# A change to a kernel

A Trainium2 kernel in Tile for eight cores. Each change is traced through the code before it is run; then its result is given, and at the end why.

## The inputs

From the reference program:

~~~python
D_MODEL = 1024
BATCH = 1
SEQ = 256
DEPTH = 2
N_EVEN = (DEPTH + 1) // 2
N_ODD = DEPTH // 2
EPS = 1e-6
CONV_W = 3
HG_HEADS = 4
HG_DK = 128
HG_DV = 128
HG_WIDTH = HG_HEADS * HG_DK
HG_CHUNK = 64
SC_WIDTH = D_MODEL - HG_WIDTH
SC_GROUPS = 8
AB_SIZES = (HG_WIDTH,) * 4 + (SC_WIDTH,) * 3
AB_IN = sum(AB_SIZES)
NSA_HEADS = 16
NSA_KV = 4
NSA_HPG = NSA_HEADS // NSA_KV
NSA_DH = D_MODEL // NSA_HEADS
CMP_LEN = 32
CMP_STRIDE = 16
CMP_HIDDEN = 256
SEL_BLOCK = 64
SEL_TOPN = 16
WINDOW = 512
NSA_QB = 64
NSA_SIZES = (NSA_HEADS * NSA_DH, 3 * NSA_HEADS) + (NSA_KV * NSA_DH,) * 6
NSA_IN = sum(NSA_SIZES)
REL_BUCKETS = 32
REL_MAX_DIST = 1024
D_FF = 2816
kernel_name = 'hybrid_hgrn2_shortconv_nsa_convffn_adaln'
_drawn_inputs = setup_float32
def setup_float32(seed: int = 0) -> dict:
    key = jax.random.key(0)
    keys = iter(jax.random.split(key, 40))
    def nrm(shape, scale):
        return jax.random.normal(next(keys), shape, jnp.float32) * scale
    D = D_MODEL
    return {
        'x': nrm((BATCH, SEQ, D), 1.0),
        'c': nrm((BATCH, D), 1.0),
        'mod_w': nrm((DEPTH, D, 6 * D), 0.5 * D ** -0.5),
        'mod_b': nrm((DEPTH, 6 * D), 0.02),
        'norm_mix_g': 1.0 + nrm((DEPTH, D), 0.02),
        'norm_ffn_g': 1.0 + nrm((DEPTH, D), 0.02),
        'ab_w_in': nrm((N_EVEN, D, AB_IN), D ** -0.5),
        'ab_w_out': nrm((N_EVEN, HG_WIDTH + SC_WIDTH, D), (HG_WIDTH + SC_WIDTH) ** -0.5),
        'hgrn_lb_logits': nrm((N_EVEN + 1, HG_WIDTH), 0.1),
        'hgrn_onorm_g': 1.0 + nrm((N_EVEN, HG_DV), 0.02),
        'sconv_w': nrm((N_EVEN, CONV_W, SC_WIDTH), CONV_W ** -0.5),
        'nsa_w_in': nrm((N_ODD, D, NSA_IN), D ** -0.5),
        'nsa_w_out': nrm((N_ODD, NSA_HEADS * NSA_DH, D), (NSA_HEADS * NSA_DH) ** -0.5),
        'nsa_cmp_pos_k': nrm((N_ODD, CMP_LEN, NSA_DH), 0.02),
        'nsa_cmp_pos_v': nrm((N_ODD, CMP_LEN, NSA_DH), 0.02),
        'nsa_cmp_w1_k': nrm((N_ODD, CMP_LEN * NSA_DH, CMP_HIDDEN), (CMP_LEN * NSA_DH) ** -0.5),
        'nsa_cmp_w2_k': nrm((N_ODD, CMP_HIDDEN, NSA_DH), CMP_HIDDEN ** -0.5),
        'nsa_cmp_w1_v': nrm((N_ODD, CMP_LEN * NSA_DH, CMP_HIDDEN), (CMP_LEN * NSA_DH) ** -0.5),
        'nsa_cmp_w2_v': nrm((N_ODD, CMP_HIDDEN, NSA_DH), CMP_HIDDEN ** -0.5),
        'rel_bias': nrm((REL_BUCKETS, NSA_HEADS), 0.5),
        'ffn_w_up': nrm((DEPTH, D, 2 * D_FF), D ** -0.5),
        'ffn_conv_w': nrm((DEPTH, CONV_W, D_FF), CONV_W ** -0.5),
        'ffn_w_down': nrm((DEPTH, D_FF, D), D_FF ** -0.5),
        'final_norm_g': 1.0 + nrm((D,), 0.02),
    }
def setup_float32(seed=0):
    import zlib
    import numpy as np
    out = dict(_drawn_inputs(seed))
    spreads = {}
    factors = {'norm_mix_g': 5.046,
     'norm_ffn_g': 28.279,
     'hgrn_lb_logits': 4.025,
     'hgrn_onorm_g': 64.0,
     'nsa_cmp_pos_k': 200.0,
     'nsa_cmp_pos_v': 200.0,
     'nsa_cmp_w1_k': 56.801,
     'nsa_cmp_w2_k': 58.605,
     'final_norm_g': 24.775,
     'nsa_cmp_w1_v': 14.307,
     'rel_bias': 64.0,
     'nsa_w_in': 3.348,
     'nsa_w_out': 3.095,
     'nsa_cmp_w2_v': 3.914}
    for name, (base, spread) in spreads.items():
        noise = np.random.default_rng([zlib.crc32(name.encode()), seed]).standard_normal(out[name].shape)
        drawn = base * np.exp(spread * noise) if base else spread * noise
        out[name] = jnp.asarray(drawn.astype(out[name].dtype))
    for name, factor in factors.items():
        out[name] = (out[name] * factor).astype(out[name].dtype)
    return out
def setup_inputs():
    return {k: jnp.asarray(v).astype(jnp.bfloat16) for k, v in setup_float32(0).items()}
~~~

## The kernel

This version passes the check below. Parts that the changes do not touch are left out, as marked.

~~~python
import contextlib
import math
import ml_dtypes
import numpy as np
import concourse.bass as bass
from concourse import mybir
F32 = mybir.dt.float32
BF = mybir.dt.bfloat16
A = mybir.ActivationFunctionType
OP = mybir.AluOpType
AX = mybir.AxisListType
GROUP = [list(range(8))]
ALL = ("core_a", "core_b", "hbm")
HEAD = ("core_a", "core_b")
NEG = -1.0e30
EPS = 1e-6
HG = 8
XH = 262
def input_shard_spec():
    return {
        "c": (None, ALL),
        "mod_w": (None, ALL, None),
# ... lines 23 to 31 left out
def rel_bucket(n):
    n = np.maximum(n, 0)
    big = 16 + (
        np.log(np.maximum(n, 16).astype(np.float32) / np.float32(16)).astype(np.float32)
        / np.float32(math.log(64.0)) * np.float32(16)
    ).astype(np.int32)
    return np.where(n < 16, n, np.minimum(big, 31))
def onehot(dist):
    out = np.zeros((33,) + dist.shape, np.float32)
    idx = np.where(dist >= 0, rel_bucket(dist), 32)
    np.put_along_axis(out, idx[None], 1.0, axis=0)
    return out
# ... lines 44 to 60 left out
def kernel(tc, ins, outs):
    with tc.manual_schedule():
        build(tc, ins, outs)
def build(tc, ins, outs):
# ... lines 65 to 76 left out
    ) as pp, tc.tile_pool(name="dr", bufs=1, space=bass.MemoryType.DRAM) as dr:
        def T(name, shape, dt=F32):
            return sb.tile(list(shape), dt, name=name)
        def TS(name, shape, dt, tag, nbytes):
            base = sb.tile([128, nbytes // 2], BF, name=name, tag=tag)
            n = int(np.prod(shape[1:]))
            ap = base[0 : shape[0], 0 : n * (2 if dt == F32 else 1)]
            if dt == F32:
                ap = ap.bitcast(F32)
            names = "abcd"[: len(shape) - 1]
            if len(names) > 1:
                ap = ap.rearrange(f"p ({' '.join(names)}) -> p {' '.join(names)}", **dict(zip(names, shape[1:])))
            return ap
        cnt = [0]
        def W(shape, dt=F32, tag=None):
            cnt[0] += 1
            return wk.tile(list(shape), dt, name=f"w{cnt[0]}", tag=tag or f"{dt}{shape}")
        def PS(dt=F32):
            cnt[0] += 1
            return pp.tile([128, 512] if dt == F32 else [128, 1024], dt, name=f"p{cnt[0]}", tag="ps")
        def gate(load, after):
            if after is not None:
                tc.add_manual_dep(
                    load.ins,
                    after.ins.name,
                    mybir.DependencyInfo(mybir.DependencyClass.Sync, mybir.DependencyReason.DATA),
                    reason="pace",
                )
            return load
# ... lines 106 to 119 left out
        def load_mod(l, part, after=None):
            o, n = ((0, 2048), (2048, 4096))[part]
            modw[l, part] = sb.tile([128, n], BF, name=f"modw{l}{part}", tag=f"modw{part}")
            for i in range(0, n, 2048):
                gate(
                    sy.dma_start(out=modw[l, part][:, i : i + 2048], in_=ins["mod_w"][l][:, o + i : o + i + 2048]), after
                )
# ... lines 127 to 133 left out
        AS = T("AS", [128, 8, 16])
# ... lines 135 to 138 left out
        def small_loads():
            sy.dma_start(
                out=rows2[0:12, :],
                in_=ins["mod_b"][:].rearrange("l (c n) -> (l c) n", n=1024)[:, bass.ds(spid * 128, 128)],
            )
            sy.dma_start(out=rows2[12:14, :], in_=ins["norm_mix_g"][:, bass.ds(spid * 128, 128)])
            sy.dma_start(out=rows2[17:19, :], in_=ins["hgrn_lb_logits"][:])
            sy.dma_start(out=rows2[20:23, :], in_=ins["sconv_w"][0])
            sy.dma_start(out=rows2[14:16, :], in_=ins["norm_ffn_g"][:])
            sy.dma_start(out=rows2[16:17, :], in_=ins["final_norm_g"][:].unsqueeze(0))
            sy.dma_start(out=pars[:], in_=par_d[bass.ds(spar, 1)].rearrange("a p c -> (a p) c"))
            sy.dma_start(out=ogb[:], in_=ins["hgrn_onorm_g"][:].to_broadcast([128, 128]))
# ... lines 151 to 157 left out
        def load_ab(i, after=None, ks=slice(0, 8)):
            gate(sy.dma_start(out=abw[:, i, ks], in_=aw[:, ks, bass.ds(i * 512 + shead * 128, 128)]), after)
# ... lines 160 to 164 left out
        abo = sb.tile([128, 2, 1024], BF, name="abo", tag="ow")
# ... lines 166 to 196 left out
        FT = [(0, 128), (128, 128), (256, 96)]
        def load_up(l, after=None, part=(0, 1)):
            if 0 in part:
                upw[l] = sb.tile([128, 2, 8, 352], BF, name=f"upw{l}", tag="upw")
            uw = ins["ffn_w_up"][l].rearrange("(k p) n -> p k n", p=128)
            for i in part:
                gate(sy.dma_start(out=upw[l][:, i], in_=uw[:, :, bass.ds(i * 2816 + spid * 352, 352)]), after)
        def load_down(l, after=None, part=(2, 0, 1)):
            if 2 in part:
                dnw[l] = sb.tile([128, 3, 1024], BF, name=f"dnw{l}", tag="dnw")
            for j in part:
                o, n = FT[j]
                gate(sy.dma_start(out=dnw[l][0:n, j], in_=ins["ffn_w_down"][l][o : o + n, :]), after)
# ... lines 210 to 214 left out
        U = [T(f"U{j}", [128, 64 >> j, 4]) for j in range(7)]
# ... lines 216 to 230 left out
        VB, VMG, VFG, VFIN, VLB, VON, VSC = 0, 12, 14, 16, 17, 19, 20
        mods = T("mods", [128, 12])
        def mod_mm(l, part):
            n = (2, 4)[part]
            p = PS()
            for S_ in range(8):
                for a_ in range(n):
                    o = 2 * (S_ * n + a_)
                    c_ = a_ * 1024 + S_ * 128
                    pe.matmul(p[:, o : o + 2], lhsT=modw[l, part][:, c_ : c_ + 128], rhs=chl[:], start=True, stop=True)
            return p
        def mod_red(l, part, p):
            n = (2, 4)[part]
            mp = T(f"mp{l}{part}", [128, 8, n])
            v.tensor_reduce(
                mp[:].rearrange("p s n -> p (s n)"), p[:, 0 : 16 * n].rearrange("p (i c) -> p i c", c=2), AX.X, OP.add
            )
            return mp
        def mod_send(l, part, p, blk, dst, mp=None):
            mp = mp or mod_red(l, part, p)
            cc = blk[0]
            inc = cc.remote_dma_broadcast_einops(dst[:], mp[:], remote_sem=cc.sems[0], rearrange="R p S f -> S p R f")
            return lambda: cc.wait_inc(cc.sems[0], inc, acquire=[dst[:]])
        def mod_sum(l, part, src):
            n = (2, 4)[part]
            i = 6 * l + 2 * part
            t = W([128, n], tag="modt")
            v.tensor_reduce(t[:], src[:].rearrange("p r n -> p n r"), AX.X, OP.add)
            v.tensor_tensor(mods[:, i : i + n], t[:], vec[:, VB + i : VB + i + n], OP.add)
        def scale_cols(dst, sci, gcol):
            v.scalar_tensor_tensor(dst, mods[:, sci : sci + 1], 1.0, vec[:, gcol : gcol + 1], OP.add, OP.mult)
        pw = PS()
        def warm_x(n):
            for i in range(n):
                pe.matmul(pw[:], lhsT=xt[:, 0, 0:128], rhs=xt[:, 0, 0:512], start=True, stop=True)
        pe.matmul(pw[0:1, 0:1], lhsT=mean[:], rhs=mean[:], start=True, stop=True)
        warm_x(5)
        ss = T("ss", [128, 3])
        rt = W([128, 2])
        dg = T("dg", [128, 2, 2, 128], BF)
        sq = W([128, 1024], BF, tag="sqx")
        def sumsq(sl, j, o, on_act):
            if on_act:
                sc.activation(sq[:, sl], xt[:, j, sl], A.Square, scale=1.0 / 32.0, accum_out=ss[:, o : o + 1])
            else:
                v.tensor_tensor_reduce(
                    sq[:, sl], xt[:, j, sl], xt[:, j, sl], 1.0 / 1024.0, EPS, OP.mult, OP.add, ss[:, o : o + 1]
                )
        def diag(j):
            js = slice(j, j + 1)
            gp.tensor_tensor(rt[:, js], ss[:, js], mhalf[:, js], OP.pow)
            v.tensor_scalar(dg[:, j, 0], identb, rt[:, js], None, OP.mult)
            v.scalar_tensor_tensor(dg[:, j, 1], identb, rt[:, js], dg[:, j, 0], OP.mult, OP.subtract)
        sumsq(slice(0, 512), 0, 0, False)
        sumsq(slice(512, 1024), 0, 2, True)
        v.tensor_tensor(ss[:, 0:1], ss[:, 0:1], ss[:, 2:3], OP.add)
        diag(0)
        v.tensor_copy(identf[:], identb)
# ... lines 289 to 298 left out
        v.tensor_reduce(
            as0[:].rearrange("p (a s) -> p s a", a=2), p[:, 0:32].rearrange("p (s a c) -> p s a c", a=2, c=2), AX.X, OP.add
        )
        last = v.tensor_tensor(as0[:], as0[:], b8[:], OP.add)
        inc = cas.remote_dma_broadcast_einops(AS[:], as0[:], remote_sem=cas.sems[0], repeat="R p f -> S p R f")
        loads0(last)
        sumsq(slice(0, 512), 1, 1, False)
        sumsq(slice(512, 1024), 1, 2, True)
        v.tensor_tensor(ss[:, 1:2], ss[:, 1:2], ss[:, 2:3], OP.add)
        diag(1)
        px = [PS() for _ in range(4)]
        def px_mm(k, j):
            for hl in range(2):
                pe.matmul(
                    px[k // 2][:, k % 2 * 256 + j * 128 : k % 2 * 256 + j * 128 + 128],
                    lhsT=xt[:, j, k * 128 : k * 128 + 128],
                    rhs=dg[:, j, hl],
                    start=hl == 0,
                    stop=hl == 1,
                )
# ... lines 319 to 321 left out
        gp.memset(warm_src[:], 1.0)
        cas.wait_inc(cas.sems[0], inc, acquire=[AS[:]])
        opened.close()
        shf = T("shf", [128, 16])
        v.tensor_reduce(shf[:], AS[:].rearrange("p r n -> p n r"), AX.X, OP.add)
        v.tensor_tensor(shf[:, 8:16], shf[:, 8:16], gcol[:], OP.mult)
        g0 = sb.tile([128, 8, 2 * XH], BF, name="g0", tag="gg")
        hi0 = g0[:, :, 2:258]
        lo0 = g0[:, :, 260:516]
        for hl in range(2):
            gp.memset(g0[:, :, 258 * hl : 258 * hl + 2], 0.0)
        def own(k, hl, a, b):
            return g0[:, k, bass.ds(epar * 128 + (258 * hl + a), b - a)]
        for k in range(8):
            xf = sb.tile([128, 256], F32, name=f"xf{k}", tag=f"xf{k % 4}")
            sc.activation(
                xf[:], px[k // 2][:, k % 2 * 256 : k % 2 * 256 + 256], A.Identity, scale=shf[:, 8 + k : 9 + k], bias=shf[:, k : k + 1]
            )
            v.tensor_copy(hi0[:, k], xf[:])
            (gp if k in (1, 3, 5) else v).tensor_tensor(lo0[:, k], xf[:], hi0[:, k], OP.subtract)
        def block(outs, sems, stream):
            stack = contextlib.ExitStack()
            cc = stack.enter_context(tc.collective(replica_groups=GROUP, shared_outs=outs, sems=sems, stream=stream))
            return cc, stack
        def send_pair(name, g, mk, x, a, sh, warms, blk, s0, middle=None):
            cc, stack = blk
            nx = g.shape[3]
            nh = (nx - 2) // 130
            warm(warms[0])
            sends = []
            for hh in range(2):
                mk(hh)
                if hh == 0:
                    for h_ in range(2):
                        send = sb.tile([128, XH], BF, name=f"{name}s{h_}", tag=f"gs{h_}")[:, 0:nx]
                        sv = send[:, 0 : nx - 2].rearrange("p (h n) -> p h n", h=nh)
                        gp.memset(sv[:, :, 129:130], 0.0)
                        gp.tensor_copy(sv[:, 0, 128:129], sh)
                        if nh == 2:
                            gp.tensor_tensor(sv[:, 1, 128:129], sh, sv[:, 0, 128:129], OP.subtract)
                        sends.append((send, sv))
                send, sv = sends[hh]
                xh = x[:, hh * 128 : hh * 128 + 128]
                sq = W([128, 128], tag="sq")
                sc.mul(sv[:, 0, 0:128], xh, a)
                v.tensor_tensor(sq[:], xh, xh, OP.mult)
                p = PS()
                pe.matmul(p[:, 0:1], lhsT=sq[:], rhs=mean[:], start=True, stop=True)
                if nh == 2:
                    v.scalar_tensor_tensor(sv[:, 1, 0:128], xh, a, sv[:, 0, 0:128], OP.mult, OP.subtract)
                v.tensor_scalar(send[:, nx - 2 : nx].bitcast(F32), p[:, 0:1], EPS / 8, None, OP.add)
                inc = cc.remote_dma_broadcast_einops(
                    g[:, hh].bitcast(F32), send.bitcast(F32), remote_sem=cc.sems[s0 + hh], repeat="R p f -> S p R f"
                )
                if middle and hh == 0:
                    middle()
                warm(warms[1 + hh])
            sent = gp.memset(probe[:], 0.0)
            for hh in range(2):
                cc.wait_inc(cc.sems[s0 + hh], inc, acquire=[g[:, hh]])
            stack.close()
            return sent
        def rstd_half(g, hh, rt):
            ms = W([128, 1], tag="ms")
            v.tensor_reduce(ms[:], g[:, hh, :, g.shape[3] - 2 : g.shape[3]].bitcast(F32).rearrange("p r j -> p j r"), AX.X, OP.add)
            gp.tensor_tensor(rt[:, hh : hh + 1], ms[:], mhalf[:, 0:1], OP.pow)
        def rstd_rows(rt, hh, dst):
            p2 = PS()
            pe.matmul(
                p2[:, 0:128], lhsT=rt[:, hh : hh + 1].to_broadcast([128, 128]), rhs=identf[:], start=True, stop=True
            )
            sc.copy(dst, p2[:, 0:128])
        def xr(g, hh, k, hl, a, b):
            return g[:, hh, k, hl * 130 + a : hl * 130 + b]
        def proj(p, wfn, rfn, hls, at=None):
            n = 8 * hls
            i = 0
            for hl in range(hls):
                for k in range(8):
                    if at and i == at[0]:
                        at[1]()
                    pe.matmul(p, lhsT=wfn(k), rhs=rfn(k, hl), start=i == 0, stop=i == n - 1)
                    i += 1
        def proj_tok(p, wfn, lfn, hls):
            n = 8 * hls
            i = 0
            for hl in range(hls):
                for k in range(8):
                    pe.matmul(p, lhsT=lfn(k, hl), rhs=wfn(k), start=i == 0, stop=i == n - 1)
                    i += 1
        yr = TS("yr", [128, 8, 128], F32, "rcv0", 4096)
        gf0 = sb.tile([128, 2, 8, XH], BF, name="gf0", tag="gf")
        m0r = T("m0r", [128, 8, 4])
        blk = block([m0r[:], yr, gf0[:]], 4, "x")
        def a2a(r_, produce, blk, between=None):
            cc, _ = blk
            send = produce()
            inc = cc.remote_dma_broadcast_einops(r_, send, remote_sem=cc.sems[1], rearrange="R p S f -> S p R f")
            if between:
                between()
            cc.wait_inc(cc.sems[1], inc, acquire=[r_])
        probe = T("probe", [128, 1], BF)
        def warm(n):
            p = PS()
            for i in range(n):
                pe.matmul(p[:], lhsT=identb, rhs=warm_src[:], start=True, stop=True)
# ... lines 428 to 470 left out
        def fill(n):
            for o, l_, r_, i in fillers[:n]:
                pe.matmul(o, lhsT=l_, rhs=r_, start=i == 0, stop=i == 15)
            del fillers[:n]
# ... lines 475 to 478 left out
        )
        att = TS("att", [128, 3, 8, 128], F32, "att", 12288)
        KL, QL = att[:, 0], att[:, 1]
        sc.activation(KL[:, 0], z[:, 128:256], A.Identity, scale=lbc[:, 2:3], bias=lbc[:, 1:2])
# ... lines 483 to 497 left out
        def level(j, k_, q_):
            lvp[j] = PS()
            pe.matmul(lvp[j][:, 0:128], lhsT=k_, rhs=q_, start=True, stop=True)
        def merge(j):
            v.copy_predicated(am[:], lvm[:, j].bitcast(mybir.dt.uint16), lvp.pop(j)[:, 0:128])
# ... lines 503 to 513 left out
            def blocks(ap):
                return ap.rearrange("p (b two h) -> p b two h", two=2, h=h)
# ... lines 516 to 538 left out
        at = T("at", [128, 128])
# ... lines 540 to 549 left out
        sq = W([128, 128], tag="sq128")
        ms = W([128, 1], tag="oms")
        sc.activation(sq[:], po[:, 0:128], A.Square, accum_out=ms[:])
        u = W([128, 130], tag="u130")
        v.tensor_tensor(u[:], psv[:, 0:130], gcs[:], OP.mult)
        v.tensor_scalar(ms[:], ms[:], 1.0 / 128.0, EPS, OP.mult, OP.add)
        ort = W([128, 1], tag="ort")
        gp.tensor_tensor(ort[:], ms[:], mhalf[:, 0:1], OP.pow)
        v.tensor_scalar(u[:, 0:2], u[:, 0:2], parf, None, OP.mult)
        y = W([128, 128], tag="y")
        v.tensor_scalar(y[:], u[:, 0:128], vec[:, VSC : VSC + 1], None, OP.mult)
        sg = T("sg", [128, 128])
        sc.activation(sg[:], pg[:, 0:128], A.Silu)
        tap = lambda j: v.scalar_tensor_tensor(
            y[:], u[:, j : j + 128], vec[:, VSC + j : VSC + j + 1], y[:], OP.mult, OP.add
        )
# ... lines 566 to 578 left out
        v.tensor_tensor(ohl[:, 0, 1], pt[:, 0:128], ohl[:, 0, 0], OP.subtract)
        m0wait = mod_send(0, 1, pm0, blk, m0r)
        x0 = T("x0", [128, 256])
        cw = T("cw", [128, 3, 6])
        ws = T("ws", [128, 3, 2])
        fa = T("fa", [128, 2])
        bc = T("bc", [128, 4, 15])
        posT = T("posT", [128, 32], BF)
        bias_row = T("bias_row", [128, 4, 384], BF)
        bias = T("bias", [128, 4, 256], BF)
        skew = dr.tile([128 * 1536], BF, name="skew")
        def side1():
            for h in range(4):
                p = PS()
                pe.matmul(p[:, 0:384], lhsT=rb[:, h : h + 1].to_broadcast([33, 128]), rhs=ohs[:], start=True, stop=True)
                sc.copy(bias_row[:, h], p[:, 0:384])
            pp_ = PS(BF)
            pe.transpose(pp_[:, 0:32], prow[:], identb[0:32, 0:32])
            sc.copy(posT[:], pp_[:, 0:32])
            pbc = PS()
            for n in range(15):
                pe.matmul(pbc[:, n * 4 : n * 4 + 4], lhsT=ohcs[:, n], rhs=rb[:], start=True, stop=True)
            sc.copy(bc[:], pbc[:, 0:60].rearrange("p (n h) -> p h n", h=4))
        def mods0():
# ... lines 603 to 612 left out
            v.tensor_reduce(
                ws[:].rearrange("p j l -> p (j l)"), cw[:].rearrange("p j (l w) -> p (j l) w", w=3), AX.X, OP.add
            )
            m0wait()
            mod_sum(0, 1, m0r)
            scale_cols(fa[:, 0:1], 4, VFG)
            side1()
        def out0():
            nonlocal last
            ys = TS("ys", [128, 8, 128], F32, "snd0", 4096)
            pys = [PS() for _ in range(4)]
            for i, (kk, hl) in enumerate(((1, 0), (1, 1), (0, 0), (0, 1))):
                for S_ in range(8):
                    pe.matmul(
                        pys[S_ // 2][:, S_ % 2 * 128 : S_ % 2 * 128 + 128],
                        lhsT=abo[:, kk, S_ * 128 : S_ * 128 + 128],
                        rhs=ohl[:, kk, hl],
                        start=i == 0 and S_ % 2 == 0,
                        stop=i == 3 and S_ % 2 == 1,
                    )
            for i in range(4):
                dst = ys[:, 2 * i : 2 * i + 2].rearrange("p a b -> p (a b)")
                last = (v.tensor_copy if i % 2 else sc.copy)(dst, pys[i][:, 0:256])
            return ys
        a2a(yr, out0, blk, mods0)
        x1 = T("x1", [128, 256])
        def mixed(y, gcol, xin, xout):
            def mk(hh):
                hs = slice(hh * 128, hh * 128 + 128)
                t = W([128, 128], tag="ysum")
                v.tensor_reduce(t[:], y.rearrange("p (h a) t -> p a t h", a=2)[:, hh], AX.X, OP.add)
                v.scalar_tensor_tensor(xout[:, hs], t[:], mods[:, gcol : gcol + 1], xin[:, hs], OP.mult, OP.add)
            return mk
        def ffn(l, mk, x, name, hls, sdt, warms, blk, g, gnext, more=(), pace=None, mid=None, between=None, side=None):
            rt = T(name + "rt", [128, 2])
            sent = send_pair(name, g, mk, x, fa[:, l : l + 1], mods[:, 6 * l + 3 : 6 * l + 4], warms, blk, 2)
            if pace:
                pace(sent)
            g2 = mods[:, 6 * l + 5 : 6 * l + 6]
            h = sb.tile([128, 3, 2, 256], BF, name=name + "h", tag="ffnh")
            gt = sb.tile([128, 3, 258], F32, name=name + "gt", tag="ffngt")
            bb = T(name + "bb", [128, 3, 2])
            rbc = sb.tile([128, 256], F32, name=name + "rb", tag="rbcf")
            pt = {}
            def up(hh, j):
                o, n = FT[j]
                pt[j] = (PS(), PS())
                for a_, p in enumerate(pt[j]):
                    w_ = 128 if hh else 129
                    proj(
                        p[0:n, 0:w_],
                        lambda k: upw[l][:, a_, k, o : o + n],
                        lambda k, hl: xr(g, hh, k, hl, 0, w_),
                        hls,
                        (6 - 6 * hh if hls == 1 else 0, lambda: rstd_rows(rt, hh, rbc[:, hh * 128 : hh * 128 + 128]))
                        if j == 0 and a_
                        else None,
                    )
            st = {}
            def e1(hh, j):
                o, n = FT[j]
                pgt, pup = pt.pop(j)
                hs = slice(hh * 128, hh * 128 + 128)
                gj = gt[0:n, j, hh * 128 : hh * 128 + 130]
                u = sb.tile([128, 128], F32, name=f"{name}u{hh}{j}", tag=f"ffu{j}")
                v.tensor_tensor(gj[:, 2:130], pgt[0:n, 0:128], rbc[0:n, hs], OP.mult)
                if hls == 2:
                    v.tensor_tensor(u[0:n], pup[0:n, 0:128], rbc[0:n, hs], OP.mult)
                if hh == 0:
                    sc.mul(gj[:, 0:2], pgt[0:n, 128:129].to_broadcast([n, 2]), -1.0)
                c = sb.tile([128, 128], F32, name=f"{name}c{hh}{j}", tag=f"ffc{j}")
                wc = lambda w_: cw[0:n, j, 3 * l + w_ : 3 * l + w_ + 1]
                sc.mul(c[0:n], gj[:, 0:128], wc(0))
                if hh == 0:
                    sc.copy(bb[0:n, j, 1:2], pup[0:n, 128:129])
                    gp.tensor_scalar(bb[0:n, j, 0:1], gj[:, 0:1], ws[0:n, j, l : l + 1], -1.0, OP.mult, OP.mult)
                if hls == 1:
                    sc.copy(u[0:n], pup[0:n, 0:128])
                    gp.tensor_tensor(u[0:n], u[0:n], rbc[0:n, hs], OP.mult)
                st[hh, j] = (n, hs, gj, c, wc, u)
            def e2(hh, j):
                n, hs, gj, c, wc, u = st[hh, j]
                for w_ in (1, 2):
                    v.scalar_tensor_tensor(c[0:n], gj[:, w_ : w_ + 128], wc(w_), c[0:n], OP.mult, OP.add)
                sc.activation(c[0:n], c[0:n], A.Silu, bias=bb[0:n, j, 0:1])
            def e3(hh, j):
                n, hs, gj, c, wc, u = st.pop((hh, j))
                if hls == 2:
                    hf = W([128, 128], tag="ffh")
                    v.scalar_tensor_tensor(hf[0:n], u[0:n], bb[0:n, j, 1:2], c[0:n], OP.add, OP.mult)
                    sc.copy(h[0:n, j, 0, hs], hf[0:n])
                    gp.tensor_tensor(h[0:n, j, 1, hs], hf[0:n], h[0:n, j, 0, hs], OP.subtract)
                else:
                    v.scalar_tensor_tensor(h[0:n, j, 0, hs], u[0:n], bb[0:n, j, 1:2], c[0:n], OP.add, OP.mult)
            def down(hh):
                hs = slice(hh * 128, hh * 128 + 128)
                pd = [PS() for _ in range(4)]
                for j, (o, n) in enumerate(FT):
                    for S_ in range(8):
                        for hl in range(hls):
                            pe.matmul(
                                pd[S_ // 2][:, S_ % 2 * 128 : S_ % 2 * 128 + 128],
                                lhsT=dnw[l][0:n, j, S_ * 128 : S_ * 128 + 128],
                                rhs=h[0:n, j, hl, hs],
                                start=j == 0 and hl == 0 and S_ % 2 == 0,
                                stop=j == 2 and hl == hls - 1 and S_ % 2 == 1,
                            )
                ysd = TS(f"{name}y{hh}", [128, 8, 128], sdt, f"snd{hh}", 4096)
                for i in range(4):
                    dst = ysd[:, 2 * i : 2 * i + 2].rearrange("p a b -> p (a b)")
                    last = (v.tensor_copy if i % 2 and hls == 1 else sc.copy)(dst, pd[i][:, 0:256])
                return ysd, last
            seq = [(hh, j) for hh in range(2) for j in range(3)]
            rcv = [TS(f"{name}r{hh}", [128, 8, 128], sdt, f"rcv{hh}", 4096) for hh in range(2)]
            rstd_half(g, 0, rt)
            more = list(more)
            cc, stack = blk = block(rcv + [gnext] + more, 4 + len(more), "y")
            def ship(hh):
                y, last = down(hh)
                inc = cc.remote_dma_broadcast_einops(
                    rcv[hh], y, remote_sem=cc.sems[len(more) + hh], rearrange="R p S f -> S p R f"
                )
                return inc, last
            for i in range(8):
                if i < 6:
                    up(*seq[i])
                if hls == 1 and i < 6:
                    e1(*seq[i])
                if 0 <= i - 1 < 6:
                    e2(*seq[i - 1])
                if 0 <= i - 2 < 6:
                    e3(*seq[i - 2])
                if hls == 2 and i < 6:
                    e1(*seq[i])
                if i == 0:
                    rstd_half(g, 1, rt)
                if side:
                    side(i, blk)
            ship(0)
            if mid:
                mid()
            inc, last = ship(1)
            if between:
                between(last)
            for hh in range(2):
                cc.wait_inc(cc.sems[len(more) + hh], inc, acquire=[rcv[hh]])
            xn = T(name + "x", [128, 256])
            sums = {}
            def mkn(hh):
                hs = slice(hh * 128, hh * 128 + 128)
                if sdt == BF:
                    if hh == 0:
                        for h_ in range(2):
                            sums[h_] = PS()
                            for r in range(8):
                                pe.matmul(
                                    sums[h_][:, 0:128], lhsT=identb, rhs=rcv[h_][:, r], start=r == 0, stop=r == 7
                                )
                    t = sums[hh]
                else:
                    t = W([128, 128], tag="ysum")
                    v.tensor_reduce(t[:], rcv[hh].rearrange("p r t -> p t r"), AX.X, OP.add)
                v.scalar_tensor_tensor(xn[:, hs], t[:, 0:128], g2, x[:, hs], OP.mult, OP.add)
            return xn, mkn, (cc, stack)
        nw = ins["nsa_w_in"][0].rearrange("(k p) n -> p k n", p=128)
        kw6 = T("kw6", [128, 8, 6, 64], BF)
# ... lines 779 to 782 left out
        def load_cmp(i):
            nm = "kv"[i]
            sy.dma_start(out=w1[i], in_=ins["nsa_cmp_w1_" + nm][0].rearrange("(m p) n -> p m n", p=128))
            sy.dma_start(out=w2[i][:], in_=ins["nsa_cmp_w2_" + nm][0].rearrange("(m p) n -> p m n", p=128))
        def loads1(after):
            load_down(0, after, (0, 1))
            load_mod(1, 0)
            for i in (0, 2, 4, 1, 3, 5):
                sy.dma_start(out=kw6[:, :, i], in_=nw[:, :, bass.ds(1072 + i * 256 + shead * 64, 64)])
            w1b = TS("w1", [128, 2, 16, 256], BF, "big", 16384)
            w1.extend(w1b[:, i] for i in range(2))
            sy.dma_start(out=skew[:].rearrange("(p f) -> p f", p=128), in_=bias_row[:].rearrange("p h f -> p (h f)"))
            load_mod(1, 1)
            load_cmp(0)
        kdup = TS("kdup", [128, 4, 8, 128], BF, "att", 12288)
        vv = T("vv", [128, 2, 2, 192], BF)
        vcm = T("vcm", [15, 192], BF)
        m6r = T("m6r", [128, 8, 2])
        m6wait = []
        swp = T("swp", [128, 128], BF)
        def dup(step, blk):
            if step == 5:
                m6wait.append(mod_send(1, 0, mod_mm(1, 0), blk, m6r))
            if step == 0:
                gp.memset(vv[:], 0.0)
                gp.memset(vcm[:], 0.0)
                for i in range(2):
                    gp.tensor_copy(swp[:, 64 * i : 64 * i + 64], identb[:, 64 - 64 * i : 128 - 64 * i])
            if 1 <= step <= 3:
                i = step - 1
                for a_ in range(2):
                    gp.tensor_copy(kdup[:, i, :, 64 * a_ : 64 * a_ + 64], kw6[:, :, i if i < 2 else 2 + 2 * a_])
        posb = T("posb", [128, 2, 2])
        w2d = T("w2d", [128, 2, 2, 64], BF)
        a1 = T("a1", [128, 1])
        def cmp_bias(i, p=None):
            p = PS()[:] if p is None else p
            for hh in range(2):
                for m in range(16):
                    pe.matmul(
                        p[:, hh : hh + 1],
                        lhsT=w1[i][:, m, hh * 128 : hh * 128 + 128],
                        rhs=posT[:, 16 * i + m : 16 * i + m + 1],
                        start=m == 0,
                        stop=m == 15,
                    )
            sc.mul(posb[:, i], p[:, 0:2], 0.5)
        def mid1():
            for a_ in range(2):
                gp.tensor_copy(w2d[:, :, a_], w2[0][:])
            m6wait[0]()
            mod_sum(1, 0, m6r)
            scale_cols(a1[:], 7, VMG + 1)
        def between1(last):
            cmp_bias(0)
        g1 = sb.tile([128, 2, 8, XH], BF, name="g1", tag="gg")
        x2, mk2, blk = ffn(
            0, mixed(yr, 2, x0, x1), x1, "f0", 2, F32, (6, 6, 1), blk, gf0, g1[:], [m6r[:]], loads1, mid1, between1, dup
        )
        now = sb.tile([128, 2, 1024], BF, name="now", tag="ow")
# ... lines 843 to 857 left out
        def middle1():
            nonlocal pmod
            warm(4)
            pmod = mod_mm(1, 1)
        pmod = None
        sent = send_pair("g1", g1, mk2, x2, a1[:], mods[:, 6:7], (3, 5, 0), blk, 3, middle1)
        mp8 = mod_red(1, 1, pmod)
        loads2(sent)
        sc.activation(junk[:], mean[:], A.Exp)
        hid = T("hid", [128, 2, 2, 2, 15], BF)
        kcs = T("kcs", [128, 2, 2, 272], BF)
        rbc1 = sb.tile([128, 256], F32, name="rbc1", tag="rbcg")
        ks = T("ks", [128, 256], BF)
        kbs = {}
        def proj_half(p, i, hh, hls):
            w_ = 128 if hh else 129
            proj(
                p[:, hh * 129 : hh * 129 + w_], lambda k: kdup[:, i, k], lambda k, hl: xr(g1, hh, k, hl, 0, w_), hls
            )
        def kc_post(p, i, hh, pool=False, low=True):
# ... lines 878 to 894 left out
        def kc_low(hh, t):
            for a_ in range(2):
                sl = slice(64 * a_, 64 * a_ + 64)
                ds_ = slice(1 - a_ + hh * 128, 129 - a_ + hh * 128)
                v.scalar_tensor_tensor(
                    kcs[sl, 0, 1, ds_], t[sl], kbs[0][sl], kcs[sl, 0, 0, ds_], OP.add, OP.subtract
                )
# ... lines 902 to 928 left out
        def hidden2(i, zz, th):
            hf = W([128, 2, 15], tag="zhf")
            v.scalar_tensor_tensor(hf[:], th[:], 1.0, zz[:], OP.add, OP.mult)
            v.tensor_copy(hid[:, i, :, 0], hf[:])
            if i == 0:
                v.tensor_tensor(hid[:, i, :, 1], hf[:], hid[:, i, :, 0], OP.subtract)
# ... lines 935 to 943 left out
        proj_tok(pvr(0), vw, lambda k, hl: xr(g1, 0, k, hl, 0, 128), 1)
        proj_tok(pvr(2), vw, lambda k, hl: xr(g1, 0, k, hl, 128, 129).to_broadcast([128, 128]), 1)
        kc_post(pk[0], 0, 0)
        rstd_half(g1, 1, rt1)
        m1 = sb.tile([128, 8, 2, 132], BF, name="m1", tag="my")
        for hl in range(2):
# ... lines 950 to 966 left out
        for i in range(2):
            p = PS()
            proj(p[:, 0:129], lambda k: qw[:, k, i * 128 : i * 128 + 128], lambda k, hl: m1[:, k, hl, 2:131], 2)
            b8 = W([128, 1], tag="b8")
            t = W([128, 128], tag="qt")
# ... lines 972 to 983 left out
        pgt = PS()
        proj_tok(pgt[:, 0:48], lambda k: gw[:, k], lambda k, hl: m1[:, k, hl, 2:130], 1)
        proj_tok(pgt[:, 48:96], lambda k: gw[:, k], lambda k, hl: xr(g1, 0, k, hl, 128, 129).to_broadcast([128, 128]), 1)
        psw = PS()
        pe.matmul(psw[:, 0:256], lhsT=swp[:], rhs=qh[:].rearrange("p a b -> p (a b)"), start=True, stop=True)
# ... lines 989 to 995 left out
        def att_scores(a_):
            for b in range(2):
                pscore[b, a_] = PS()
                pe.matmul(pscore[b, a_][:], lhsT=identb, rhs=bias[:, a_:4:2], start=True, stop=False)
            for b in (a_, 1 - a_):
                bs = slice(64 * b, 64 * b + 64)
                for i in range(2):
                    pe.matmul(
                        pscore[b, a_][:, i * 256 : i * 256 + 256],
                        lhsT=(qh if a_ == b else qsw)[bs, i],
                        rhs=ks[bs],
                        start=False,
                        stop=i == 1,
                    )
        def att_max(b, a_):
            v.tensor_reduce(
                nms[:, a_, b], pscore[b, a_][:].rearrange("p (h k) -> p h k", h=2), AX.X, OP.max, negate=True
            )
        def att_exp(b, a_):
            p = pscore.pop((b, a_))
            pb = sb.tile([128, 2, 256], BF, name=f"pb{b}{a_}", tag=f"pb{b}{a_}")
            for i in range(2):
                sc.activation(
                    pb[:, i],
                    p[:, i * 256 : i * 256 + 256],
                    A.Exp,
                    bias=nms[:, a_, b, i : i + 1],
                    accum_out=dens[:, a_, b, i : i + 1],
                )
            pbs[b, a_] = pb
        def att_scale(a_, bs=(0, 1)):
            if 0 in bs:
                v.reciprocal(dens[:, a_], dens[:, a_])
                v.tensor_tensor(dens[:, a_], dens[:, a_], gates[:, 1:3, a_], OP.mult)
            for b in bs:
                for i in range(2):
                    if b and i:
                        gp.tensor_scalar(pbs[b, a_][:, i], pbs[b, a_][:, i], dens[:, a_, b, i : i + 1], None, OP.mult)
                    elif b and a_:
                        sc.mul(pbs[b, a_][:, i], pbs[b, a_][:, i], dens[:, a_, b, i : i + 1])
                    else:
                        v.tensor_scalar(pbs[b, a_][:, i], pbs[b, a_][:, i], dens[:, a_, b, i : i + 1], None, OP.mult)
        pos_ = {}
        def att_tr(b, a_):
            pb = pbs.pop((b, a_))
            pt = PS(BF)
            for i in range(2):
                for j in range(2):
                    s_ = (2 * i + j) * 128
                    pe.transpose(pt[:, s_ : s_ + 128], pb[:, i, j * 128 : j * 128 + 128], identb)
            return pt
        def att_evac(b, a_, pt, on_act):
            pbT = sb.tile([128, 4, 128], BF, name=f"pbT{b}{a_}", tag=f"pbT{b}{a_}")
            (sc.copy if on_act else v.tensor_copy)(pbT[:].rearrange("p a b -> p (a b)"), pt[:, 0:512])
            return pbT
        def att_pv(b, a_, pbT):
            if a_ not in pos_:
                pos_[a_] = PS()
            for i in range(2):
                for j in range(2):
                    pe.matmul(
                        pos_[a_][:, 0:128],
                        lhsT=vv[:, j, b, 64 - 64 * i : 192 - 64 * i],
                        rhs=pbT[:, 2 * i + j],
                        start=b == 0 and i + j == 0,
                        stop=False,
                    )
        gates = T("gates", [128, 3, 2, 2])
        yr1 = TS("yr1", [128, 8, 128], BF, "rcv0", 4096)
        gf1 = TS("gf1", [128, 2, 8, 132], BF, "gf", 32 * XH)
        m8r = T("m8r", [128, 8, 4])
        kcm = T("kcm", [128, 15])
        att_scores(0)
        v.scalar_tensor_tensor(gb48[:], pgt[:, 0:48], r21[:, 1:2], gb48[:], OP.mult, OP.add)
        att_max(0, 0)
        sc.activation(gb48[:], gb48[:], A.Tanh, scale=0.5)
        for i, (t, b8) in enumerate(qts):
            sc.activation(qf[:, i], t[:], A.Identity, bias=b8[:])
        pzk = w1_mm(0)
        att_exp(0, 0)
        att_max(1, 0)
        zk = hidden(0, pzk)
        v.scalar_tensor_tensor(
            vv[:, 0, :, 64:128],
            pvv[:, 0:128].rearrange("p (b d) -> p b d", b=2),
            rt1[:, 0:1],
            vb[:].rearrange("p (b d) -> p b d", b=2),
            OP.mult,
            OP.add,
        )
        att_scores(1)
        blk = block([m8r[:], yr1, gf1], 4, "x")
        v.tensor_scalar(
            gates[:],
            gb48[:].rearrange("p (b h) -> p b h", b=3)[:, :, bass.ds(vhead * 4, 4)].rearrange("p b (i a) -> p b a i", a=2),
            0.5,
            0.5,
            OP.mult,
            OP.add,
        )
        gates_op = gp.tensor_scalar(gates[:, 0], gates[:, 0], pval, None, OP.mult)
        load_up(1, gates_op)
        load_down(1)
        att_exp(1, 0)
        hidden2(0, *zk)
        proj_half(pk[1], 1, 1, 1)
        att_max(0, 1)
        pkc = PS()[:, 0:15]
        for hl in range(2):
            for hh in range(2):
                pe.matmul(
                    pkc, lhsT=w2d[:, hh].rearrange("p a d -> p (a d)"), rhs=hid[:, 0, hh, hl],
                    start=hl + hh == 0, stop=hl + hh == 2,
                )
        att_exp(0, 1)
        proj_tok(pvr(1), vw, lambda k, hl: m1[:, k, hl, 2:130], 1)
        v.tensor_copy(kcm[:], pkc)
        kc_post(pk[1], 1, 1, True)
# ... lines 1114 to 1127 left out
        cmp_bias(1, pgt[:, 96:98])
        warm(1)
        att_scale(0)
        pT00 = att_tr(0, 0)
# ... lines 1132 to 1136 left out
        mx = W([128, 4], tag="mx")
        v.tensor_reduce(mx[:], scs[:], AX.X, OP.max)
        v.tensor_tensor(scs[:], scs[:], mx[:].unsqueeze(2).to_broadcast([128, 4, 15]), OP.subtract)
        pc = W([128, 4, 15], BF, tag="pc")
# ... lines 1141 to 1145 left out
        dc = W([128, 4], tag="dc")
        v.tensor_reduce(dc[:], pc[:], AX.X, OP.add)
        v.reciprocal(dc[:], dc[:])
        v.tensor_tensor(
# ... lines 1150 to 1160 left out
        for hh in range(2):
            pe.matmul(pvc[0:15, 0:64], lhsT=hid[:, 1, hh, 0], rhs=w2[1][:, hh], start=hh == 0, stop=hh == 1)
        pcT = T("pcT", [15, 4, 128], BF)
        m8wait = mod_send(1, 1, None, blk, m8r, mp8)
        pT01 = att_evac(0, 1, pT01, True)
        pT11 = att_evac(1, 1, pT11, True)
# ... lines 1167 to 1170 left out
        def att_cmp(a_):
            for i in range(2):
                pe.matmul(
                    pos_[a_][:, 0:128],
                    lhsT=vcm[:, 64 - 64 * i : 192 - 64 * i],
                    rhs=pcT[:, a_ + 2 * i],
                    start=False,
                    stop=i == 1,
                )
            (v.tensor_copy if a_ else sc.copy)(oT[:, a_], pos_[a_][:, 0:128])
        def out1():
            ys1 = TS("ys1", [128, 8, 128], BF, "snd0", 4096)
            att_pv(1, 0, pT10)
            att_pv(0, 1, pT01)
# ... lines 1185 to 1188 left out
            for a_ in range(2):
                for S_ in range(8):
                    pe.matmul(
                        py[S_ // 2][:, S_ % 2 * 128 : S_ % 2 * 128 + 128],
                        lhsT=now[:, a_, S_ * 128 : S_ * 128 + 128],
                        rhs=oT[:, a_],
                        start=a_ == 0 and S_ % 2 == 0,
                        stop=a_ == 1 and S_ % 2 == 1,
                    )
            for i in range(4):
                dst = ys1[:, 2 * i : 2 * i + 2].rearrange("p a b -> p (a b)")
                (v.tensor_copy if i % 2 else sc.copy)(dst, py[i][:, 0:256])
            sc.activation(junk[:], mean[:], A.Silu)
            return ys1
        def idle1():
            warm(2)
            mod_sum(1, 1, m8r)
            scale_cols(fa[:, 1:2], 10, VFG + 1)
        a2a(yr1, out1, blk, idle1)
        x3 = T("x3", [128, 256])
        fg = TS("fg", [128, 2, 8, 132], BF, "gf2", 4224)
        x4, mk4, (cc, stack) = ffn(1, mixed(yr1, 8, x2, x3), x3, "f1", 1, BF, (8, 5, 1), blk, gf1, fg)
        fo = TS("fo", [128, 2, 8, 128], BF, "att", 12288)
        fs = [sb.tile([128, 132], BF, name=f"fs{hh}", tag=f"gs{hh}") for hh in range(2)]
        xg = [W([128, 128], tag="xa") for hh in range(2)]
        for hh in range(2):
            gp.memset(fs[hh][:, 130:132], 0.0)
        def scaled(hh):
            mk4(hh)
            v.tensor_scalar(xg[hh][:], x4[:, hh * 128 : hh * 128 + 128], vec[:, VFIN : VFIN + 1], None, OP.mult)
        scaled(0)
        for hh in range(2):
            sq = W([128, 128], tag="sq")
            sc.activation(sq[:], x4[:, hh * 128 : hh * 128 + 128], A.Square)
            p = PS()
            pe.transpose(p[:, 0:128], xg[hh][:], identf[:])
            p2 = PS()
            pe.matmul(p2[:, 0:1], lhsT=sq[:], rhs=mean[:], start=True, stop=True)
            sc.copy(fs[hh][:, 0:128], p[:, 0:128])
            if hh == 0:
                scaled(1)
            v.tensor_scalar(fs[hh][:, 128:130].bitcast(F32), p2[:, 0:1], EPS / 8, None, OP.add)
            inc = cc.remote_dma_broadcast_einops(
                fg[:, hh].bitcast(F32), fs[hh][:].bitcast(F32), remote_sem=cc.sems[2 + hh], repeat="R p f -> S p R f"
            )
        for hh in range(2):
            cc.wait_inc(cc.sems[2 + hh], inc, acquire=[fg[:, hh]])
        stack.close()
        frt = T("frt", [128, 2])
        for hh in range(2):
            ms = W([128, 1], tag="ms")
            v.tensor_reduce(ms[:], fg[:, hh, :, 128:130].bitcast(F32).rearrange("p r j -> p j r"), AX.X, OP.add)
            gp.tensor_tensor(frt[:, hh : hh + 1], ms[:], mhalf[:, 0:1], OP.pow)
        for hh in range(2):
            v.tensor_scalar(fo[:, hh, 0:6], fg[:, hh, 0:6, 0:128], frt[:, hh : hh + 1], None, OP.mult)
            sc.mul(fo[:, hh, 6:8], fg[:, hh, 6:8, 0:128], frt[:, hh : hh + 1])
            (sc if hh else sy).dma_start(
                out=out[0][hh * 128 : hh * 128 + 128, :].rearrange("p (r n) -> p r n", r=8), in_=fo[:, hh]
            )
~~~

## The check

Each version is built for the chip and then run in the instruction-level simulator with its race detector on. The run must end, and the outputs must be finite and agree with the reference within bounds. A version can fail by a data race, a semaphore race, a deadlock, NaN or inf, wrong values, a read of memory that it has not written, or a refusal by the build. The simulator fills memory that was never written with NaN and refuses most reads of bytes that still belong to an earlier tile. Tile gives a tile its slot at its first write; tiles of one tag take their slots in the order in which the code first writes them, while other ready work may be reordered; a deadlock over slots is found when the kernel is built.

## Change 1, to the kernel above

~~~diff
--- before.py
+++ after.py
@@ -343,10 +343,11 @@
             stack = contextlib.ExitStack()
             cc = stack.enter_context(tc.collective(replica_groups=GROUP, shared_outs=outs, sems=sems, stream=stream))
             return cc, stack
-        def send_pair(name, g, mk, x, a, sh, warms, blk, s0, middle=None):
+        def send_pair(name, g, mk, x, a, sh, warms, blk, s0, middle=None, st=None):
             cc, stack = blk
             nx = g.shape[3]
-            nh = (nx - 2) // 130
+            nh = nx // 130
+            ss = T(f"{name}ss", [128, 2]) if st is not None else None
             warm(warms[0])
             sends = []
             for hh in range(2):
@@ -354,7 +355,7 @@
                 if hh == 0:
                     for h_ in range(2):
                         send = sb.tile([128, XH], BF, name=f"{name}s{h_}", tag=f"gs{h_}")[:, 0:nx]
-                        sv = send[:, 0 : nx - 2].rearrange("p (h n) -> p h n", h=nh)
+                        sv = send[:, 0 : 130 * nh].rearrange("p (h n) -> p h n", h=nh)
                         gp.memset(sv[:, :, 129:130], 0.0)
                         gp.tensor_copy(sv[:, 0, 128:129], sh)
                         if nh == 2:
@@ -364,26 +365,39 @@
                 xh = x[:, hh * 128 : hh * 128 + 128]
                 sq = W([128, 128], tag="sq")
                 sc.mul(sv[:, 0, 0:128], xh, a)
+                def ship():
+                    return cc.remote_dma_broadcast_einops(
+                        g[:, hh].bitcast(F32), send.bitcast(F32), remote_sem=cc.sems[s0 + hh], repeat="R p f -> S p R f"
+                    )
+                if st is not None:
+                    inc = ship()
                 v.tensor_tensor(sq[:], xh, xh, OP.mult)
                 p = PS()
                 pe.matmul(p[:, 0:1], lhsT=sq[:], rhs=mean[:], start=True, stop=True)
                 if nh == 2:
                     v.scalar_tensor_tensor(sv[:, 1, 0:128], xh, a, sv[:, 0, 0:128], OP.mult, OP.subtract)
-                v.tensor_scalar(send[:, nx - 2 : nx].bitcast(F32), p[:, 0:1], EPS / 8, None, OP.add)
-                inc = cc.remote_dma_broadcast_einops(
-                    g[:, hh].bitcast(F32), send.bitcast(F32), remote_sem=cc.sems[s0 + hh], repeat="R p f -> S p R f"
-                )
+                stat = send[:, nx - 2 : nx].bitcast(F32) if st is None else ss[:, hh : hh + 1]
+                v.tensor_scalar(stat, p[:, 0:1], EPS / 8, None, OP.add)
+                if st is None:
+                    inc = ship()
+                else:
+                    cc.remote_dma_broadcast_einops(
+                        st[:, hh], stat, remote_sem=cc.sems[s0 + 2 + hh], repeat="R p f -> S p R f"
+                    )
                 if middle and hh == 0:
                     middle()
                 warm(warms[1 + hh])
             sent = gp.memset(probe[:], 0.0)
             for hh in range(2):
                 cc.wait_inc(cc.sems[s0 + hh], inc, acquire=[g[:, hh]])
+                if st is not None:
+                    cc.wait_inc(cc.sems[s0 + 2 + hh], inc, acquire=[st[:, hh]])
             stack.close()
             return sent
-        def rstd_half(g, hh, rt):
+        def rstd_half(g, hh, rt, st=None):
             ms = W([128, 1], tag="ms")
-            v.tensor_reduce(ms[:], g[:, hh, :, g.shape[3] - 2 : g.shape[3]].bitcast(F32).rearrange("p r j -> p j r"), AX.X, OP.add)
+            stat = g[:, hh, :, g.shape[3] - 2 : g.shape[3]].bitcast(F32) if st is None else st[:, hh]
+            v.tensor_reduce(ms[:], stat.rearrange("p r j -> p j r"), AX.X, OP.add)
             gp.tensor_tensor(rt[:, hh : hh + 1], ms[:], mhalf[:, 0:1], OP.pow)
         def rstd_rows(rt, hh, dst):
             p2 = PS()
@@ -643,9 +657,9 @@
                 v.tensor_reduce(t[:], y.rearrange("p (h a) t -> p a t h", a=2)[:, hh], AX.X, OP.add)
                 v.scalar_tensor_tensor(xout[:, hs], t[:], mods[:, gcol : gcol + 1], xin[:, hs], OP.mult, OP.add)
             return mk
-        def ffn(l, mk, x, name, hls, sdt, warms, blk, g, gnext, more=(), pace=None, mid=None, between=None, side=None):
+        def ffn(l, mk, x, name, hls, sdt, warms, blk, g, gnext, more=(), pace=None, mid=None, between=None, side=None, stg=None):
             rt = T(name + "rt", [128, 2])
-            sent = send_pair(name, g, mk, x, fa[:, l : l + 1], mods[:, 6 * l + 3 : 6 * l + 4], warms, blk, 2)
+            sent = send_pair(name, g, mk, x, fa[:, l : l + 1], mods[:, 6 * l + 3 : 6 * l + 4], warms, blk, 2, None, stg)
             if pace:
                 pace(sent)
             g2 = mods[:, 6 * l + 5 : 6 * l + 6]
@@ -724,7 +738,7 @@
                 return ysd, last
             seq = [(hh, j) for hh in range(2) for j in range(3)]
             rcv = [TS(f"{name}r{hh}", [128, 8, 128], sdt, f"rcv{hh}", 4096) for hh in range(2)]
-            rstd_half(g, 0, rt)
+            rstd_half(g, 0, rt, stg)
             more = list(more)
             cc, stack = blk = block(rcv + [gnext] + more, 4 + len(more), "y")
             def ship(hh):
@@ -745,7 +759,7 @@
                 if hls == 2 and i < 6:
                     e1(*seq[i])
                 if i == 0:
-                    rstd_half(g, 1, rt)
+                    rstd_half(g, 1, rt, stg)
                 if side:
                     side(i, blk)
             ship(0)
@@ -1062,8 +1076,9 @@
                     )
         gates = T("gates", [128, 3, 2, 2])
         yr1 = TS("yr1", [128, 8, 128], BF, "rcv0", 4096)
-        gf1 = TS("gf1", [128, 2, 8, 132], BF, "gf", 32 * XH)
+        gf1 = TS("gf1", [128, 2, 8, 130], BF, "gf", 32 * XH)
         m8r = T("m8r", [128, 8, 4])
+        gs1 = T("gs1", [128, 2, 8, 1])
         kcm = T("kcm", [128, 15])
         att_scores(0)
         v.scalar_tensor_tensor(gb48[:], pgt[:, 0:48], r21[:, 1:2], gb48[:], OP.mult, OP.add)
@@ -1084,7 +1099,7 @@
             OP.add,
         )
         att_scores(1)
-        blk = block([m8r[:], yr1, gf1], 4, "x")
+        blk = block([m8r[:], yr1, gf1, gs1[:]], 6, "x")
         v.tensor_scalar(
             gates[:],
             gb48[:].rearrange("p (b h) -> p b h", b=3)[:, :, bass.ds(vhead * 4, 4)].rearrange("p b (i a) -> p b a i", a=2),
@@ -1207,7 +1222,7 @@
         a2a(yr1, out1, blk, idle1)
         x3 = T("x3", [128, 256])
         fg = TS("fg", [128, 2, 8, 132], BF, "gf2", 4224)
-        x4, mk4, (cc, stack) = ffn(1, mixed(yr1, 8, x2, x3), x3, "f1", 1, BF, (8, 5, 1), blk, gf1, fg)
+        x4, mk4, (cc, stack) = ffn(1, mixed(yr1, 8, x2, x3), x3, "f1", 1, BF, (8, 5, 1), blk, gf1, fg, between=lambda last: warm(4), stg=gs1)
         fo = TS("fo", [128, 2, 8, 128], BF, "att", 12288)
         fs = [sb.tile([128, 132], BF, name=f"fs{hh}", tag=f"gs{hh}") for hh in range(2)]
         xg = [W([128, 128], tag="xa") for hh in range(2)]
~~~

### Trace

1. Hunks in order.
 - `send_pair`: new `st` argument, `nh = nx // 130`, new tile `ss = T(f"{name}ss", [128, 2])`, made only when `st` is given.
 - The `sv` view becomes `send[:, 0 : 130 * nh]`.
 - The send becomes a closure `ship()`. With `st` it is issued before the sum of squares, and the statistic goes in a second broadcast into `st[:, hh]` on semaphore `s0 + 2 + hh`, with a second wait.
 - `rstd_half` gains `st` and reads `st[:, hh]`.
 - `ffn` gains `stg`, passed to `send_pair` and to both `rstd_half` calls.
 - `gf1` shrinks from 132 to 130 columns in tag `gf`; `gs1 = T("gs1", [128, 2, 8, 1])` is new.
 - The second "x" block shares `gs1[:]` and goes from 4 to 6 semaphores.
 - The second `ffn` call adds `between=lambda last: warm(4)` and `stg=gs1`.

2. The `nh` arithmetic. For gf0 and g1, nx = 262, so 262 // 130 = 2 and 130 * 2 = 260, equal to the former nx - 2. For gf1, nx = 130, so nh = 1 and `sv` covers columns 0..129. The writers are `sc.mul` (0..127), `gp.tensor_copy` (128) and `gp.memset` (129), so all 130 columns are written before `ship()`. As F32 that is 65 words, and the row pitch of 260 bytes is a multiple of 4. These views agree.

3. Does `ship()` bind the wrong `hh` or `send`? It is called within the same trip, after `send, sv = sends[hh]`: trip 0 uses sends[0] and semaphore `s0`, trip 1 uses sends[1] and semaphore `s0 + 1`. On the `st is None` path `ship()` still comes after the statistic is written into `send`. Binding is right on both paths.

4. Early shipping with `st`: does a later write touch the bytes being sent? With nh = 1 the `sv[:, 1, ...]` write is skipped, and `stat` is `ss[:, hh : hh + 1]`, outside `send`. The two trips write ss columns 0 and 1 separately. No overlap there.

5. Semaphores of the block: 0 is `mod_send`, 1 is `a2a`, 2 and 3 are the gf1 halves, 4 and 5 the statistics. Six are requested, and s0 = 2 gives at most index 5, so each index has one use. The statistic waits reuse `inc` from the gf1 send. Whether a one-word broadcast returns the same count is not printed. The Trainium skill's DMA page says that each DMA brings its semaphore to the full 16 whatever number of engines it uses, so a count independent of shape is plausible, though the remote helper's own count stays unseen.

6. Readers of the statistic. `st[:, hh]` is [128, 8, 1], rearranged to [128, 1, 8], and reduced over X into `ms` [128, 1]: the shape of the former bitcast slice. `xr` on gf1 reads columns up to 128 at hl = 0, within 130. `fg` keeps 132 columns and its own path. `warm(4)` takes one `ps` tile, writes it and drops it, as the other `warm` calls do; `warm_src` was set by `gp.memset`.

7. New tiles and their tags. `T` is `sb.tile(list(shape), dt, name=name)` with no tag, so the tag falls back to the name. It cannot be one tag for the whole helper, since long-lived tiles such as `shf`, `x0` and `mods` all come through that one line. `f1ss` becomes tag "f1ss", which no printed line uses otherwise. What of `T("gs1", ...)`? Its tag becomes "gs1". The send tiles are `sb.tile([128, XH], BF, name=f"{name}s{h_}", tag=f"gs{h_}")`; h_ = 1 gives tag "gs1". The final `fs[1]` uses `tag=f"gs{hh}"` with hh = 1, again "gs1". So the new receive tile shares a tag with the send tiles.

8. How many slots has the tag? The line that opens `sb` is left out. The printed tags number their own alternates by hand (`gs0`/`gs1`, `rcv0`/`rcv1`, `xf{k % 4}`), which fits one slot per tag.

9. Walk tag "gs1" in code order: f0s1, g1s1, then gs1, f1s1, fs1. f0s1 and g1s1 are finished once their broadcasts have read them. gs1 is handed out as a shared output at `blk = block([m8r[:], yr1, gf1, gs1[:]], 6, "x")`, ahead of the second `ffn`. In that `ffn`, `send_pair` on trip hh = 0 makes both send tiles, and `gp.memset(sv[:, :, 129:130], 0.0)` is the first write of f1s1. That write needs the slot of gs1.

10. When is gs1 released? After its last reader, `rstd_half(g, 1, rt, stg)`, in the `i == 0` trip of `ffn`. That read follows `cc.wait_inc(cc.sems[s0 + 2 + hh], ...)` for hh = 1, which needs the hh = 1 statistic from every core. It also follows the wait on gf1 half 1, whose data is sent out of f1s1. So f1s1's first write waits for gs1's release, gs1's release waits for the hh = 1 exchange, and that exchange needs f1s1 filled. This is a cycle.

11. Does another slot time avoid it? Suppose gs1 counts as first written only at the statistic broadcast into `st[:, 0]`. Then f1s1, first written earlier in trip 0, holds the slot until its hh = 1 send has read it, and that send is written after the `st[:, 0]` broadcast and the work behind it. gs1 must also have an address on every core before peers write into it. Program order blocks that variant too. No printed line frees either tile early.

12. Weighing. The views, indices and readers of the split statistic agree. The fault is the name "gs1" meeting the tag `gs{h_}`: two tiles that must live at the same time in one slot. It does not depend on timing, and the build's slot allocation should meet it before anything is simulated. What stays uncertain is the hidden slot count of `sb` and the count returned for the small broadcast. The forecast is a deadlock over slots, found when the kernel is built.

Verdict before the run: it deadlocks (chance of passing: 12 in 100).

### Result

The version deadlocked.

~~~text
concourse.bass_interp.DeadlockException: Deadlock detected!
Tile f1s1_1950 (needed by I-1951, InstMemset from kernel.py::359) is waiting for a slot of tag 'gs1' of pool 'sb' (bufs=1); all of that tag's slots are held by gs1_1605.
If the tiles on a line above must be live at the same time, raise bufs= for their tag or give some of them another tag.
Core 0, ins I-1952, InstTensorCopy from kernel.py::360 deadlocked waiting for instruction I-1951, InstMemset from kernel.py::359 to start in instruction I-1952
Core 0, ins I-1955, InstRemoteDMABroadcastHostgenTriggerAnt from kernel.py::369 deadlocked waiting for instruction I-1952, InstTensorCopy from kernel.py::360 to start in instruction I-1955
Core 0, ins I-1960, InstRemoteDMABroadcastHostgenTriggerAnt from kernel.py::384 deadlocked waiting for instruction I-1955, InstRemoteDMABroadcastHostgenTriggerAnt from kernel.py::369 to start in instruction I-1960
Core 0, ins I-1972, InstRemoteDMABroadcastHostgenTriggerAnt from kernel.py::369 deadlocked waiting for instruction I-1951, InstMemset from kernel.py::359 to complete in instruction I-1972
Core 0, ins I-1972, InstRemoteDMABroadcastHostgenTriggerAnt from kernel.py::369 deadlocked waiting for instruction I-1952, InstTensorCopy from kernel.py::360 to complete in instruction I-1972
Core 0, ins I-1972, InstRemoteDMABroadcastHostgenTriggerAnt from kernel.py::369 deadlocked waiting for instruction I-1971, InstActivation from kernel.py::367 to complete in instruction I-1972
Core 0, ins I-1972, InstRemoteDMABroadcastHostgenTriggerAnt from kernel.py::369 deadlocked waiting for instruction I-1960, InstRemoteDMABroadcastHostgenTriggerAnt from kernel.py::384 to start in instruction I-1972
Core 0, ins I-1977, InstRemoteDMABroadcastHostgenTriggerAnt from kernel.py::384 deadlocked waiting for instruction I-1972, InstRemoteDMABroadcastHostgenTriggerAnt from kernel.py::369 to start in instruction I-1977
[cut]
~~~

## Trying a fix

Step 9 found this fault: f1s1_1950, whose first write is the memset I-1951 at line 359, waits for the single slot of tag 'gs1' (bufs=1), held by gs1_1605. `T("gs1", ...)` made that holder; its name can become a tag of its own. The message is cut.

~~~diff
--- before.py
+++ after.py
@@ -1079,5 +1079,5 @@
         gf1 = TS("gf1", [128, 2, 8, 130], BF, "gf", 32 * XH)
         m8r = T("m8r", [128, 8, 4])
-        gs1 = T("gs1", [128, 2, 8, 1])
+        gs1 = T("statrcv1", [128, 2, 8, 1])
         kcm = T("kcm", [128, 15])
         att_scores(0)
~~~

The statistic's receive tile gets the tag statrcv1, which no printed line uses, so tag gs1 passes between send tiles only and the memset can start. The tile now adds 64 bytes of data per partition to a pool whose total is not printed. The block of six semaphores and the one-word broadcast have not yet run. Both are pushes of 16 per semaphore, so the reused `inc` should match; a pass is likely. Chance of passing: 84 in 100.

The patched version passed the check.

The run confirms that a tag of its own for the receive tile ends the deadlock, and that the block of six semaphores and the reused `inc` pass with it; the patched version was not run on a chip. No run tested the `warm(4)` hunk alone. The patch cures the fault and keeps the early send and the separate statistic. It gives up only space for one more small tile. The code shows no second place to mend.

## Why change 1 failed

The rule that decides the case is that two tiles which must be live at once cannot share a tag with one slot. The single slot per tag comes from the message; the clash of names comes from the code, where `T` passes only `name=name` and the send tiles use `tag=f"gs{h_}"`.

Before the change, f0s1, g1s1, f1s1 and fs[1] used the tag in turn, each done once its send had read it.

On a chip. The build stops while the instructions are being ordered, so no program exists and nothing reaches a chip.

The trace in hindsight. The forecast was right. Step 7 decided it by setting `T("gs1", ...)` beside `tag=f"gs{h_}"`; step 9's order of the five tiles is correct.

One false link is in step 10: "It also follows the wait on gf1 half 1". Here `cc.wait_inc` holds no engine, and its `acquire=[g[:, hh]]` does not delay a read of gs1. The true link is issue order: I-1977 waits for I-1972 to start. The stall already begins in trip 0, where I-1955 waits for I-1952.

Step 8's single slot was a guess about a left-out line; `bufs=1` confirms it. Step 11's variant is moot, as gs1 is the holder. Step 5's doubt about reusing `inc` is settled for this check: both pushes count alike, and the patched version keeps it and passes.

To carry over. When a change adds a tile whose tag defaults to its name, compare that name with every tag built by an f-string in the same pool, at each index it takes. If two such tiles must live at once in a one-slot tag, look for a cycle from the holder's last reader back to the waiting tile's first write.
